# A change to a kernel

A Trainium2 kernel in Tile. Each change is traced through the code before it is run; then its result is given, and at the end why.

## The inputs

From the reference program:

~~~python
D_MODEL = 1024
BATCH = 1
SEQ = 2048
DEPTH = 1
DEC_BATCH = 8
DEC_SEQ = 8
PAST_LEN = 2048
PAGE_SIZE = 128
ATTN_WIDTH = D_MODEL // 2
POOL_WIDTH = D_MODEL - ATTN_WIDTH
HEAD_DIM = 64
N_HEADS = ATTN_WIDTH // HEAD_DIM
N_KV_HEADS = 2
GROUP = N_HEADS // N_KV_HEADS
WINDOW = 128
BLOCK = 128
ROPE_THETA = 10000.0
POOL_WINDOWS = (2, 4, 8, 16)
N_POOL_GROUPS = len(POOL_WINDOWS)
POOL_CG = POOL_WIDTH // N_POOL_GROUPS
POOL_BUF = max(POOL_WINDOWS) - 1
D_FF = 4 * D_MODEL
PLE_DIM = 256
EPS = 1e-6
Q_COLS = N_HEADS * HEAD_DIM
KV_COLS = N_KV_HEADS * HEAD_DIM
IN_COLS = Q_COLS + 2 * KV_COLS + POOL_WIDTH
NEG = -1e30
kernel_name = "hymba_pool_swa_sink_decoder_step"
_drawn_inputs = setup_inputs
def setup_inputs(seed: int = 0) -> dict:
    key = jax.random.key(seed)
    ks = jax.random.split(key, 24)
    f32 = jnp.float32
    nrm = lambda k, s: jax.random.normal(k, s, f32)
    gain = lambda k, n: 1.0 + 0.1 * nrm(k, (DEPTH, n))
    return {
        "x_prompt": nrm(ks[0], (BATCH, SEQ, D_MODEL)),
        "x_sample": nrm(ks[1], (DEC_BATCH, DEC_SEQ, D_MODEL)),
        "state_k": nrm(ks[2], (DEPTH, DEC_BATCH, WINDOW, N_KV_HEADS, HEAD_DIM)),
        "state_v": nrm(ks[3], (DEPTH, DEC_BATCH, WINDOW, N_KV_HEADS, HEAD_DIM)),
        "state_pool": nrm(ks[4], (DEPTH, DEC_BATCH, POOL_BUF, POOL_WIDTH)),
        "p_prompt": nrm(ks[5], (DEPTH, BATCH, SEQ, PLE_DIM)),
        "p_sample": nrm(ks[6], (DEPTH, DEC_BATCH, DEC_SEQ, PLE_DIM)),
        "w_in": nrm(ks[7], (DEPTH, D_MODEL, IN_COLS)) * D_MODEL ** -0.5,
        "attn_sinks": 0.5 * nrm(ks[8], (DEPTH, N_HEADS)),
        "pool_w": nrm(ks[9], (DEPTH, N_POOL_GROUPS, POOL_CG, POOL_CG)) * POOL_CG ** -0.5,
        "pool_scale": gain(ks[10], POOL_WIDTH),
        "g_attn_out": gain(ks[11], ATTN_WIDTH),
        "g_pool_out": gain(ks[12], POOL_WIDTH),
        "w_out": nrm(ks[13], (DEPTH, ATTN_WIDTH + POOL_WIDTH, D_MODEL)) * (ATTN_WIDTH + POOL_WIDTH) ** -0.5,
        "g_pre_mix": gain(ks[14], D_MODEL),
        "g_post_mix": gain(ks[15], D_MODEL),
        "g_pre_mlp": gain(ks[16], D_MODEL),
        "g_post_mlp": gain(ks[17], D_MODEL),
        "w_up": nrm(ks[18], (DEPTH, D_MODEL, D_FF)) * D_MODEL ** -0.5,
        "w_down": nrm(ks[19], (DEPTH, D_FF, D_MODEL)) * D_FF ** -0.5,
        "w_ple": nrm(ks[20], (DEPTH, PLE_DIM, D_MODEL)) * PLE_DIM ** -0.5,
        "w_ple_gate": nrm(ks[21], (DEPTH, D_MODEL, D_MODEL)) * D_MODEL ** -0.5,
        "b_ple_gate": 0.01 * nrm(ks[22], (DEPTH, D_MODEL)),
    }
def setup_inputs(seed=0):
    import zlib
    import numpy as np
    out = dict(_drawn_inputs(seed))
    spreads = {}
    factors = {'attn_sinks': 8.0, 'b_ple_gate': 57.55}
    for name, (base, spread) in spreads.items():
        noise = np.random.default_rng([zlib.crc32(name.encode()), seed]).standard_normal(out[name].shape)
        drawn = base * np.exp(spread * noise) if base else spread * noise
        out[name] = __import__('jax').numpy.asarray(drawn.astype(out[name].dtype))
    for name, factor in factors.items():
        out[name] = (out[name] * factor).astype(out[name].dtype)
    return out
~~~

## The kernel

This version passes the check below. Parts that the changes do not touch are left out, as marked.

~~~python
# ... lines 1 to 5 stand in the diff
from concourse import mybir
from concourse._compat import with_exitstack
F32 = mybir.dt.float32
F32R = mybir.dt.float32r
BF16 = mybir.dt.bfloat16
AF = mybir.ActivationFunctionType
ALU = mybir.AluOpType
PSUM = bass.MemoryType.PSUM
P = 128
D = 1024
SEQ = 2048
NDEC = 8
TDEC = 8
NS = NDEC * TDEC
PAST = 2048
WIN = 128
HD = 64
NH = 8
DFF = 4096
# ... lines 25 to 28 left out
NT = SEQ // P
# ... lines 30 to 33 left out
C_ICNT = C_SMASK + 2 * 192
C_HOT = C_ICNT + 64
C_COLS = C_HOT + 4
ORDER = "f f f f l f a f f p a f f f f f a f p f a f f l a a p"
ORDERW = "e a e f f l f f f f p a f f f e f a f f p a f f f f p a a l"
ORDER1 = "f a f f f l a f f f p f a f f f f f p l f a a a p"
# ... lines 40 to 45 stand in the diff
    c = np.zeros((P, C_COLS), np.float32)
    p = np.arange(P)[:, None]
    j = np.arange(256)[None, :]
    c[:, C_MASK : C_MASK + 256] = np.where((j > p) & (j <= p + P), 0.0, NEG)
    b4, t = p // 32, p % 8
    for q in range(2):
        o = C_SMASK + q * 192
        js = np.arange(P)[None, :]
        c[:, o : o + P] = np.where(js > t, 0.0, NEG)
        jn = np.arange(NS)[None, :]
        ok = (jn // TDEC == q * 4 + b4) & (jn % TDEC <= t)
        c[:, o + P : o + 192] = np.where(ok, 0.0, NEG)
    for g, w in enumerate(POOL_W):
# ... lines 59 to 70 left out
def trunk(ctx: ExitStack, tc: tile.TileContext, i: dict, o: dict):
    nc = tc.nc
    V, A, G, T, SY = nc.vector, nc.scalar, nc.gpsimd, nc.tensor, nc.sync
# ... lines 74 to 76 left out
    p_t = i["p_t"].rearrange("(k p) t -> p k t", p=P)
    w_in, w_out, w_up, w_down = (i[n][0] for n in ("w_in", "w_out", "w_up", "w_down"))
    w_ple, w_gate = i["w_ple"][0], i["w_ple_gate"][0]
    yp = o["y_prompt"][0]
    ys = o["y_sample"].rearrange("b t d -> (b t) d")
    def xrows(t):
        return xs if t < 0 else xp[t * P : (t + 1) * P]
    cp = ctx.enter_context(tc.tile_pool(name="cp", bufs=1))
    dp = ctx.enter_context(tc.tile_pool(name="dp", bufs=1, space=bass.MemoryType.DRAM))
    ident = cp.tile([P, P], F32, name="ident")
    G.memset(ident, 0.0)
    G.affine_select(out=ident, in_=ident, compare_op=ALU.not_equal, fill=1.0, base=0, pattern=[[-1, P]], channel_multiplier=1)
# ... lines 89 to 99 left out
    def queue(out, in_):
        tc.keep_in_program_order(SY.dma_start(out, in_))
    def lo_of(out, full, hi, eng=V):
        eng.tensor_tensor(out=out, in0=full, in1=hi.bitcast(F32), op=ALU.subtract)
    def mm3(ps, lhs, rhs, first, last):
        T.matmul(ps, lhs[0], rhs[0], start=first, stop=False)
        T.matmul(ps, lhs[0], rhs[1], start=False, stop=False)
        T.matmul(ps, lhs[1], rhs[0], start=False, stop=last)
    def rstd_of(pool, ss, n, dim, cols=1):
        r = pool.tile([P, cols], F32, tag="rst", bufs=6, name="rst")
        G.tensor_scalar(out=r[:n], in0=ss, scalar1=1.0 / dim, scalar2=EPS, op0=ALU.mult, op1=ALU.add)
        q = pool.tile([P, cols], F32, tag="rsq", bufs=6, name="rsq")
        G.tensor_tensor(out=q[:n], in0=r[:n], in1=mhalf[:n].to_broadcast([n, cols]) if cols > 1 else mhalf[:n], op=ALU.pow)
        return q
    def pool(stack, name, bufs=1, **k):
        return stack.enter_context(tc.tile_pool(name=name, bufs=bufs, reuse_waits="tile", **k))
    def halves(x):
        return x[:, 0:4], x[:, 4:8]
    class Ring:
        def __init__(self, stack, name, k, **how):
            self.name, self.n, self.stack, self.how = name, 0, stack, how
            self.slots = []
            self.more(k)
        def more(self, k, stack=None):
            for _ in range(k):
                self.slots.append(pool(stack or self.stack, f"{self.name}{len(self.slots)}", **self.how))
# ... lines 126 to 130 left out
        def tile(self, shape, dt, slot=None, **k):
            p = slot or self.slots[self.n % len(self.slots)]
            self.n += slot is None
            return p.tile(shape, dt, tag=self.name, bufs=1, name=self.name, **k)
# ... lines 135 to 138 left out
    def sumsq(few, src, n, junk):
        ss = few.tile([P, 1], F32, tag="ss", bufs=3, name="ss")
        A.activation(out=junk[:n], in_=src, func=AF.Square, accum_out=ss[:n])
        return rstd_of(few, ss[:n], n, D)
    def fold(into, ps, tag="y", bufs=2, rows=512):
        s = into.tile([P, 512], F32, tag=tag, bufs=bufs, name="fold", padded_shape=[P, rows])
        V.tensor_copy(s[:NS], ps[NS:])
        V.tensor_tensor(out=ps[:NS], in0=ps[:NS], in1=s[:NS], op=ALU.add)
    def mmt(t, ps, a, w, first, last, more=False):
# ... lines 148 to 150 left out
        both = (ps, a, w[0])
# ... lines 152 to 156 left out
    def split_into(dst, src, copy, eng=V):
        copy(out=dst[:, 0], in_=src)
        lo_of(dst[:, 1], src, dst[:, 0], eng)
    class Mixed:
        def __init__(self, stack):
            self.wo = [pool(stack, f"wo{k}") for k in range(8)]
            self.msp, self.mrp = pool(stack, "msp"), pool(stack, "mrp")
            self.early = pool(stack, "early")
            self.w, self.m, self.z = {}, {}, {}
# ... lines 166 to 179 left out
        def product(self, t, nh, bank, into=None):
# ... lines 181 to 183 left out
            pab = [bank.tile([P, 512], F32, tag="acc", name="pab") for _ in range(2)]
# ... lines 185 to 211 left out
    with ExitStack() as sa:
        sw = sa.enter_context(ExitStack())
        wp = sw.enter_context(tc.tile_pool(name="wp", bufs=1, reuse_waits="tile"))
        fp = sw.enter_context(tc.tile_pool(name="fp", bufs=2, reuse_waits="tile"))
        ca = sa.enter_context(tc.tile_pool(name="ca", bufs=1, side="right", reuse_waits="tile"))
        pa = sa.enter_context(tc.tile_pool(name="pa", bufs=2, side="right", reuse_waits="tile"))
        scp = sa.enter_context(tc.tile_pool(name="scp", bufs=2, space=PSUM))
        tr = sa.enter_context(tc.tile_pool(name="tr", bufs=2, space=PSUM))
# ... lines 220 to 223 left out
            ps = tr.tile([P, 4, P], F32, tag="tr", name="spin")
# ... lines 225 to 243 left out
        pw = ca.tile([P, 2, 4, P], F32R, name="pw")
        def load_w_in(k, part):
            c0, cw = (0, 768) if part == 0 else (768, 512)
            raw = over.pool.tile([P, cw], F32, tag="raw", bufs=9, name="raw", padded_shape=[P, 768])
# ... lines 248 to 253 left out
            raw, sc = (over.pool.tile([P, 512], F32, tag="raw", bufs=9, name="raw", padded_shape=[P, 768]) for _ in range(2))
# ... lines 255 to 270 left out
            xt = fp.tile([P, 8, P], F32, tag="xt", bufs=2, name="xt")
# ... lines 272 to 288 left out
            cs = fp.tile([P, 128], F32, tag="cs", bufs=2, name="cs")
            r0 = SEQ if t < 0 else t * P
            queue(cs[:n], i["rope"][r0 : r0 + n])
            junk = fp.tile([P, D], BF16, tag="junk", bufs=1, name="junk")
# ... lines 293 to 371 left out
                    ps = tr.tile([P, 4, P], F32R, tag="tr", name="trk")
# ... lines 373 to 383 left out
                        ps = tr.tile([P, 4, P], F32R, tag="tr", name="trq")
# ... lines 385 to 400 left out
                    d = dp.tile([NS, c], F32, name="fresh")
# ... lines 402 to 410 left out
                pr = over.pool.tile([P, 4, 256], F32, tag="pr", bufs=2, name="pr")
# ... lines 412 to 452 left out
            part = over.pool.tile([P, 4, P], F32, tag="part", bufs=1, name="part")
# ... lines 454 to 457 left out
                    ps = tr.tile([P, 4, P], F32, tag="tr", name="trp")
                    for hh in range(4):
                        T.transpose(ps[:, hh, :], pr[:, hh, kb * P : (kb + 1) * P], ident)
                    pt = over.pool.tile([P, 2, 4, P], F32R, tag="pt", bufs=3, name="pt")
# ... lines 462 to 487 left out
            ps = tr.tile([P, 4, P], F32, tag="tr", name="tru")
# ... lines 489 to 560 left out
            ps = tr.tile([P, 512], F32, tag="tr", name="trq")
# ... lines 562 to 616 left out
                pt = tr.tile([P, 2, 2, P], F32, tag="tr", name="trps")
# ... lines 618 to 634 left out
        over_s = tc.tile_pool(name="over_s", bufs=1, side="right", reuse_waits="tile")
# ... lines 636 to 679 left out
        last = iter(())
        for t in range(-1, NT):
# ... lines 682 to 690 left out
            if t < 0:
# ... lines 692 to 696 left out
                over.pool = sa.enter_context(tc.tile_pool(name="over_p", bufs=1, side="right", reuse_waits="tile"))
                run(f)
            else:
                e = split_w_out((t - 3) % 4, (t - 3) // 4) if 3 <= t < 11 else iter(())
                if t == NT - 1:
                    sw.close()
                    s2 = ctx.enter_context(ExitStack())
                    mixed = Mixed(s2)
                    bank = sw.enter_context(tc.tile_pool(name="first", bufs=2, space=PSUM, reuse_waits="tile"))
                    e = mixed.first(bank)
                order = {NT - 2: ORDER1, NT - 1: ORDER2}.get(t, ORDERW if 3 <= t < 11 else ORDER)
                weave(order, a=attention(t, kp, qT, mix, sq), p=p, f=f, l=last, e=e)
                last = finish(t, mix, sq)
        run(last)
        sw.close()
    with ExitStack() as sb:
        acc = pool(sb, "acc", 6, space=PSUM)
        trb = pool(sb, "trb", 2, space=PSUM)
        def pairs_of(tp):
            return (2 * tp, 2 * tp + 1) if tp >= 0 else (-1,)
        def wid(tp):
            return P if tp >= 0 else NS // 2
        def pieces(tp):
            at = tp * P if tp >= 0 else NT // 2 * P
            end, out = at + wid(tp), []
            c = at
            while c < end:
                n = min(end, (c // UP_N + 1) * UP_N) - c
                out.append((c // UP_N, c % UP_N, c - at, n))
                c += n
            return out
        N_BLOCKS = (SEQ + NS) // 2 // UP_N
        A11, A12, A22, S1, S2, S3, S4 = range(7)
        hfd = [dp.tile([P, 7, 4, UP_N], F32, name=f"hfd{b}") for b in range(N_BLOCKS)]
# ... lines 731 to 736 stand in the diff
            eng.tensor_tensor(out=s[:, 2], in0=a11, in1=a21, op=ALU.subtract)
            eng.tensor_tensor(out=s[:, 3], in0=a12, in1=s[:, 1], op=ALU.subtract)
        s2r = sb.enter_context(ExitStack())
        with s2:
            p2 = pool(s2r, "p2", side="right")
            gpost, gmlp = rows_of(p2, "g_post_mix"), rows_of(p2, "g_pre_mlp")
            def mix_out(t, nh):
                if t not in mixed.z:
                    mixed.z[t] = p2.tile([P, D], F32, tag="z", bufs=2, name="z")
                    mixed.load(t)
                for _ in mixed.product(t, nh, acc, p2):
                    pass
            added = {}
            def first_residual(t):
                n = tn(t)
                z = mixed.z[t]
                xt = p2.tile([P, D], F32, tag="xt", bufs=2, name="xt")
                SY.dma_start(xt[:n], xrows(t))
                rs = sumsq(p2, z[:n], n, p2.tile([P, D], BF16, tag="junk", bufs=1, name="junk"))
# ... lines 756 to 758 left out
                rs = sumsq(p2, xt[:n], n, z)
# ... lines 760 to 765 left out
                    ps = trb.tile([P, 4, P], F32, tag="tr", name="trx")
# ... lines 767 to 810 left out
        def products(rounds):
            last = []
            for quads in rounds:
# ... lines 814 to 824 left out
                last = quads
            for q in last:
                q.end()
        with ExitStack() as s3:
# ... lines 829 to 844 left out
            def load_ops(b, ks=OPS):
                o7 = {}
                for k in ks:
                    f = sp3.tile([P, 4, UP_N], F32)
                    SY.dma_start(f, hfd[b][:, k])
                    o7[k] = ops[PLACES[b][OPS.index(k)]].tile([P, 2, 4, UP_N], F32R)
                    split_into(o7[k], f, A.copy)
                return o7
            def space():
                operands(NT // 2 - 1, *late_h)
                s2r.close()
# ... lines 856 to 861 stand in the diff
                def rows(dst, r, c):
                    c0 = j * 256 + c * P
                    SY.dma_start(dst, w_up[r * 512 : (r + 1) * 512, c0 : c0 + P].rearrange("(k p) f -> p k f", p=P))
                def put(src):
                    g = g3.tile([P, 2, 4, P], F32R)
                    split_into(g, src, A.copy)
                    return g
                def diff(t, x, y):
                    V.tensor_tensor(out=t, in0=x, in1=y, op=ALU.subtract)
                rows(b11, 0, 0)
                if b == 0:
                    rows(t3, 0, 1)
# ... lines 874 to 886 left out
            class UpQuad:
                def __init__(self, b, j, o7, w):
                    self.b, self.j, self.o7, self.w = b, j, o7, w
                def begin(self):
                    self.r = p3.tile([P, 2, 2, UP_N], F32, tag="r", bufs=2, name="r")
                    if self.ahead:
                        self.ahead()
                def bank(self):
                    return acc.tile([P, 512], F32, tag="acc", name="up")[:, :UP_N]
                def product(self, ps, op, k, fresh):
                    a, w = self.o7[op], self.w[k]
                    for c in range(4):
                        l = (w[:, 0, c], w[:, 1, c])
                        r = (a[:, 0, c], a[:, 1, c])
                        st = fresh and c == 0
                        T.matmul(ps, l[0], r[0], start=st, stop=False, skip_group_check=not fresh)
                        T.matmul(ps, l[0], r[1], start=False, stop=False, skip_group_check=not fresh)
                        T.matmul(ps, l[1], r[0], start=False, stop=c == 3, skip_group_check=not fresh)
                def snap(self, ps):
                    s = p3.tile([P, UP_N], F32, tag="snap", bufs=4, name="snap")
                    with tc.high_priority():
                        A.copy(out=s, in_=ps)
                    return s
                def out(self, ps, s, h, c):
                    t = p3.tile([P, UP_N], F32, tag="t", bufs=2, name="t")
                    with tc.high_priority():
                        V.tensor_tensor(out=t, in0=ps, in1=s, op=ALU.add)
                        V.scalar_tensor_tensor(out=self.r[:, c, h], in0=t, scalar=0.0, in1=t, op0=ALU.max, op1=ALU.mult)
                def p1(self):
                    self.x = self.bank()
                    self.product(self.x, A11, 0, True)
                    self.s1 = self.snap(self.x)
                def p2(self):
                    y = self.bank()
                    self.product(y, A12, 1, True)
                    self.out(y, self.s1, 0, 0)
                def p6(self):
                    self.product(self.x, S2, 2, False)
                    self.s2 = self.snap(self.x)
                def p7(self):
                    self.z = self.bank()
                    self.product(self.z, S3, 3, True)
                def p5(self):
                    self.product(self.x, S1, 4, False)
                    self.out(self.z, self.snap(self.x), 1, 1)
                def end(self):
# ... lines 933 to 940 left out
                    for tp in range(-1, NT // 2):
                        for blk, off, c0, n in pieces(tp):
                            if blk == self.b:
                                dst = ffd[tp][:, 2 * self.j : 2 * self.j + 2, :, c0 : c0 + n].rearrange("p c h n -> p (c h) n")
                                SY.dma_start(dst, r[:, :, off : off + n])
            def up_rounds():
                todo = [(b, j) for b in range(N_BLOCKS) for j in range(DFF // 256)]
# ... lines 948 to 951 left out
                def begin(k):
                    if k < len(rounds):
                        coming[k] = up_weights(*todo[k])
                        next(coming[k])
# ... lines 956 to 963 left out
                sp3.slots.append(sp_late.slots[0])
                sp3.n = 1
                o7s[0].update(load_ops(0, OPS[5:]))
# ... lines 967 to 969 left out
                behind = {
                    0: {"p6": late_first, "p5": lambda: residual_late(1)},
                    1: {"p6": turn_late, "p5": turn_late},
                    2: {"p2": space},
                }
                for k, r in enumerate(rounds):
# ... lines 976 to 981 stand in the diff
                        q.ahead, q.then = None, {}
                    quads[-1].ahead = ahead
                    quads[-1].then = behind.get(k, {})
                    yield quads
# ... lines 986 to 992 stand in the diff
        raws.how = {}
        raws.more(1)
        turned8 = Ring(sb, "ms", 3)
        def wtile(src):
# ... lines 997 to 1035 stand in the diff
                def quarter(k, c):
                    rows = w_down[g * 512 : (g + 1) * 512, c * 512 : (c + 1) * 512].rearrange("(j k p) f -> k p j f", k=2, p=P)
                    q = raws.tile([P, 2, 512], F32)
                    load = SY.dma_start(q, rows[k])
                    if g > 0:
                        tc.keep_in_program_order(load)
                    return q
                def diff(t, x, y):
                    tc.keep_in_program_order(G.tensor_tensor(out=t, in0=x, in1=y, op=ALU.subtract))
                    return t
                b11, b21 = quarter(0, 0), quarter(1, 0)
                yield wtile(b11)
                yield wtile(b21)
                b12, b22 = quarter(0, 1), quarter(1, 1)
                t1 = diff(b11, b12, b11)
                t2 = diff(raws.tile([P, 2, 512], F32), b22, t1)
# ... lines 1052 to 1073 left out
            class DownQuad:
                def __init__(self, g, tp, o7, w):
                    self.g, self.tp, self.o7, self.w = g, tp, o7, w
                def begin(self):
                    if self.ahead:
                        self.ahead()
                def bank(self):
                    return acc.tile([P, 512], F32, tag="acc", name="dn")
                def product(self, ps, op, k, fresh):
                    m, c0, step = self.o7[op]
                    w = self.w[k]
                    for j in range(2):
                        l = (m[:, 0, c0 + step * j], m[:, 1, c0 + step * j])
                        r = (w[:, 0, j], w[:, 1, j])
                        T.matmul(ps, l[0], r[0], start=fresh and j == 0, stop=False, skip_group_check=not fresh)
                        T.matmul(ps, l[0], r[1], start=False, stop=False, skip_group_check=not fresh)
                        T.matmul(ps, l[1], r[0], start=False, stop=j == 1, skip_group_check=not fresh)
                def add(self, ps, h, c, first=False):
# ... lines 1092 to 1097 left out
                def p1(self):
                    self.x = self.bank()
                    self.product(self.x, A11, 0, True)
                    self.add(self.x, 0, 0, True)
                def p2(self):
                    y = self.bank()
                    self.product(y, A12, 1, True)
                    self.add(y, 0, 0)
                def p6(self):
                    self.product(self.x, S2, 2, False)
                    self.add(self.x, 1, 0, True)
                def p7(self):
                    self.z = self.bank()
                    self.product(self.z, S3, 3, True)
                def p5(self):
                    self.product(self.x, S1, 4, False)
                    self.add(self.x, 1, 1, True)
                    self.add(self.z, 1, 1)
                def end(self):
                    self.product(self.x, S4, 5, False)
# ... lines 1118 to 1123 stand in the diff
                m = few.tile([P, 4, P], F32R, tag="mss", bufs=1, name="mss")
                A.copy(out=m[:, :, :NS], in_=fr)
                lo_of(m[:, :, NS:], fr, m[:, :, :NS])
                return m
            def sample_down(g, w, m):
                def add(ps, c, first):
                    z = zs[-1][:, c * 512 : (c + 1) * 512]
                    with tc.high_priority():
                        if first and g == 0:
                            A.copy(out=z, in_=ps)
                        else:
                            V.tensor_tensor(out=z, in0=ps, in1=z, op=ALU.add)
                def product(ps, odd, wk, first, last, more=False):
                    for j in range(2):
                        mmt(-1, ps, m[:, 2 * j + odd], (wk[:, 0, j], wk[:, 1, j]), first and j == 0, last and j == 1, more)
                x, y = (acc.tile([P, 512], F32, tag="acc", name="dn") for _ in range(2))
# ... lines 1140 to 1146 left out
            def fold_sample():
                z = zs[-1]
                for c in range(2):
                    ns = slice(c * 512, c * 512 + 512)
                    s = few.tile([P, 512], F32, tag="mss", bufs=1, name="fold")
                    V.tensor_copy(s[:NS], z[NS:, ns])
                    V.tensor_tensor(out=z[:NS, ns], in0=z[:NS, ns], in1=s[:NS], op=ALU.add)
            def down_quads():
                n_groups, n_pairs = DFF // 512, NT // 2
                todo = [(g, tp) for g in range(n_groups) for tp in range(n_pairs)]
                ws = {0: list(down_weights(0))}
                held, coming = {0: ff_operands(0, 0)}, {}
                def quad(k):
                    g, tp = todo[k]
                    q = DownQuad(g, tp, held.pop(k), ws[g])
                    def ahead():
# ... lines 1163 to 1165 left out
                        if g == 1 and tp == 7:
                            queue(o["new_k_sample"][0, :, : WIN - TDEC], i["state_k"][0, :, TDEC:])
                            queue(o["new_v_sample"][0, :, : WIN - TDEC], i["state_v"][0, :, TDEC:])
                            queue(o["new_pool_sample"][0, :, : HALO - TDEC], i["state_pool"][0, :, TDEC:])
                        if tp == 0:
                            coming[-1] = sample_operands(g)
                        if tp == 2:
                            sample_down(g, ws[g], coming[-1])
                        if g + 1 < n_groups:
                            if tp >= 2:
                                w = ws.setdefault(g + 1, [])
                                w += islice(coming.setdefault(g + 1, down_weights(g + 1)), 2 if tp == 7 else 1)
                        else:
# ... lines 1179 to 1188 stand in the diff
                for k in range(n - 2):
                    q = quad(k)
                    if k == n - 3:
                        q.then = {"p2": lambda: held.update({n - 1: ff_operands(*todo[n - 1])})}
# ... lines 1193 to 1258 stand in the diff
    ("new_k_prompt", (1, 1, WIN, 2, HD)),
    ("new_v_prompt", (1, 1, WIN, 2, HD)),
    ("new_pool_prompt", (1, 1, HALO, 512)),
    ("new_k_sample", (1, NDEC, WIN, 2, HD)),
    ("new_v_sample", (1, NDEC, WIN, 2, HD)),
    ("new_pool_sample", (1, NDEC, HALO, 512)),
]
_INS = [
    "x_prompt", "x_sample", "state_k", "state_v", "state_pool", "p_prompt", "p_sample", "w_in", "attn_sinks", "pool_w",
    "pool_scale", "g_attn_out", "g_pool_out", "w_out", "g_pre_mix", "g_post_mix", "g_pre_mlp", "g_post_mlp", "w_up",
    "w_down", "w_ple", "w_ple_gate", "b_ple_gate",
# ... lines 1270 to 1297 left out
~~~

## The check

Each version is built for the chip and then run in the instruction-level simulator with its race detector on. The run must end, and the outputs must be finite and agree with the reference within bounds. A version can fail by a data race, a semaphore race, a deadlock, NaN or inf, wrong values, a read of memory that it has not written, or a refusal by the build. The simulator fills memory that was never written with NaN and refuses most reads of bytes that still belong to an earlier tile. Tile gives a tile its slot at its first write; tiles of one tag take their slots in the order in which the code first writes them, while other ready work may be reordered; a deadlock over slots is found when the kernel is built. The race detector takes semaphore waits and drains, with what follows from them, as order. Queue order serves between TensorE's matmuls and transposes, except in the row-tile case below; on another engine it does not order a compute instruction's write after an earlier compute instruction's read, whatever the distance. It also counts as data races, when nothing orders them, two engines on one PSUM bank and 32-partition quadrant, reads included; two matmuls from different row tiles of one tiling mode into one bank and quadrant; and two Pool instructions in which different Q7 cores both read or both write the same 16 partitions, the cores being counted from each operand's start partition. A wait on an engine's compute instruction covers its earlier compute instructions. Most reads of SBUF or PSUM bytes last written under another tensor's name are refused, padding included.

## Change 1, to the kernel above

~~~diff
--- before.py
+++ after.py
@@ -1,5 +1,5 @@
 from contextlib import ExitStack, nullcontext
-from itertools import islice, zip_longest
+from itertools import cycle, islice, zip_longest
 import numpy as np
 import concourse.bass as bass
 import concourse.tile as tile
@@ -40,6 +40,8 @@
 ORDER2 = "e a p l a a e l a p e a e p e e"
 ORDER0 = "f a f a a p a a p a a f f f a f p f"
 UP_N = 352
+SPILLED = (1, 2, 3, 4, 5)
+GATE_ORDER = (0, 6, 7, 1, 2, 3, 4, 5)
 def tn(t):
     return NS if t < 0 else P
 def constant_table():
@@ -731,6 +733,9 @@
         ffd = {tp: dp.tile([P, DFF // P, 2, wid(tp)], F32, name=f"ffd{tp + 1}") for tp in range(-1, NT // 2)}
         upt = [dp.tile([P, 4, 4, P], F32, name=f"upt{j}") for j in range(DFF // 256)]
         x1d = {t: dp.tile([P, D], F32, name=f"x1d{t + 1}") for t in range(-1, NT)}
+        gwd = [[dp.tile([P, 2, 2, 512], F32, name=f"gwd{k}{u}") for u in range(2)] for k in range(7)]
+        pld = {tp: [dp.tile([P, 2, 512], F32, name=f"pld{tp + 1}{k}") for k in range(2)] for tp in range(-1, NT // 2)}
+        zd = {tp: dp.tile([P, 2, D], F32, name=f"zd{tp}") for tp in SPILLED}
         def a_sums(eng, s, a11, a12, a21, a22):
             eng.tensor_tensor(out=s[:, 0], in0=a21, in1=a22, op=ALU.add)
             eng.tensor_tensor(out=s[:, 1], in0=s[:, 0], in1=a11, op=ALU.subtract)
@@ -856,6 +861,73 @@
                 for n in ("x0", "x1"):
                     ops[n] = Ring(s3, n, 1)
                 g3.first(3)
+            def gate_sums(st):
+                gw = pool(st, "gw")
+                for c in range(4):
+                    raw = gw.tile([P, 7, 512], F32, tag="raw", bufs=1, name="graw")
+                    b11, b21, t2, t3, t1, b22, t4 = (raw[:, k] for k in range(7))
+                    for dst, r, h in ((b11, 0, 0), (t3, 0, 1), (b22, 1, 1), (b21, 1, 0)):
+                        SY.dma_start(dst, w_gate[r * 512 + c * P : r * 512 + c * P + P, h * 512 : h * 512 + 512])
+                    yield
+                    for t, x, y in ((t1, t3, b11), (t2, b22, t1), (t3, b22, t3), (t4, b21, t2)):
+                        G.tensor_tensor(out=t, in0=x, in1=y, op=ALU.subtract)
+                    yield
+                    for k in range(7):
+                        w = gw.tile([P, 2, 512], F32R, tag="w", bufs=1, name="gw")
+                        split_into(w, raw[:, k], A.copy)
+                        yield
+                        SY.dma_start(gwd[k][c // 2][:, :, c % 2], w.bitcast(F32))
+            def embeddings(st):
+                ep = pool(st, "ep")
+                todo = [(nh, t) for nh in range(2) for t in range(-1, NT)]
+                raw, split, out = {}, {}, {}
+                def load(k):
+                    if k < len(todo):
+                        t = todo[k][1]
+                        n, c0 = tn(t), t * P if t >= 0 else SEQ
+                        raw[k] = ep.tile([P, 2, P], F32, tag="pt", bufs=2, name="pt")
+                        SY.dma_start(raw[k][:, :, :n], p_t[:, :, c0 : c0 + n])
+                def part(k):
+                    if k < len(todo):
+                        n = tn(todo[k][1])
+                        split[k] = ep.tile([P, 2, 2, P], F32R, tag="pe", bufs=2, name="pe")
+                        split_into(split[k][:, :, :, :n], raw.pop(k)[:, :, :n], A.copy)
+                def store(k):
+                    if k in out:
+                        nh, t = todo[k]
+                        h = t % 2 if t >= 0 else 0
+                        SY.dma_start(pld[t // 2][nh ^ h][: tn(t), h], out.pop(k)[: tn(t)])
+                load(0)
+                for k, (nh, t) in enumerate(todo):
+                    if t < 0:
+                        w = ep.tile([P, 2, 2, 512], F32R, tag="w", bufs=1, name="pw")
+                        for c in range(2):
+                            r = ep.tile([P, 512], F32, tag="raw", bufs=1, name="pr")
+                            SY.dma_start(r, w_ple[c * P : c * P + P, nh * 512 : nh * 512 + 512])
+                            yield
+                            split_into(w[:, :, c], r, A.copy)
+                            yield
+                    if k == 0:
+                        part(0)
+                        load(1)
+                        yield
+                    load(k + 2)
+                    part(k + 1)
+                    n = tn(t)
+                    pe = split.pop(k)
+                    ps = trb.tile([P, 512], F32, tag="tr", name="pl")
+                    for c in range(2):
+                        mm3(ps[:n], (pe[:, 0, c, :n], pe[:, 1, c, :n]), (w[:, 0, c], w[:, 1, c]), c == 0, c == 1)
+                    out[k] = ep.tile([P, 512], F32, tag="pl", bufs=2, name="plo")
+                    A.mul(out=out[k][:n], in_=ps[:n], mul=0.5)
+                    store(k - 1)
+                    yield
+                store(len(todo) - 1)
+            def beside():
+                for what in (gate_sums, embeddings):
+                    with ExitStack() as st:
+                        yield from what(st)
+            aside = beside()
             def up_weights(b, j):
                 raw = raw3.tile([P, 7, 4, P], F32)
                 b11, b21, b22, t2, t3, t1, t4 = (raw[:, k] for k in range(7))
@@ -976,6 +1048,8 @@
                     quads = [UpQuad(*r[0], o7s[r[0][0]], held.pop(k))]
                     def ahead(k=k, b=r[-1][0], j=r[-1][1]):
                         begin(1) if k == 0 else prepare(k + 1)
+                        for _ in islice(aside, 2 if k > 2 else 0):
+                            pass
                         if j == DFF // 256 - 2 and b + 1 < N_BLOCKS:
                             o7s[b + 1] = load_ops(b + 1)
                     for q in quads:
@@ -986,7 +1060,15 @@
             products(up_rounds())
         raws = Ring(sb, "raws", 4, side="right")
         zp = pool(sb, "zp", side="right")
-        zs = {t: zp.tile([P, D], F32, name=f"z{t + 1}") for t in range(-1, NT)}
+        zs = {-1: zp.tile([P, D], F32, name="zsample")}
+        zr = Ring(sb, "z", NT // 2, side="right")
+        zr.how = {}
+        pair_rows = {}
+        def rows_at(tp, slot):
+            z = pair_rows[tp] = zr.tile([P, 2, D], F32, slot=zr.slots[slot])
+            zs.update({2 * tp: z[:, 0], 2 * tp + 1: z[:, 1]})
+        for tp in range(NT // 2):
+            rows_at(tp, tp)
         few = pool(sb, "few")
         wr = Ring(sb, "wr", 10)
         wr.slots = [wr.slots[k] for k in (4, 5, 6, 0, 1, 2, 3, 7, 8, 9)]
@@ -997,39 +1079,46 @@
             w = wr.tile([P, 2, 2, 512], F32R)
             split_into(w, src, A.copy)
             return w
-        def gate_unit(load):
-            raw = raws.tile([P, 2, 512], F32)
-            queue(raw, load.rearrange("(k p) f -> p k f", p=P))
-            return wtile(raw)
-        wgs, wps = {}, {}
-        def gate_weights():
-            for nh in range(2):
-                ns = slice(nh * 512, nh * 512 + 512)
-                for u in range(4):
-                    wgs[u, nh] = gate_unit(w_gate[u * 256 : (u + 1) * 256, ns])
-                    yield
-                wps[nh] = gate_unit(w_ple[:, ns])
-                yield
-        gate_loads = gate_weights()
+        def whole(ring, k, shape=(P, 2, 8, P), dt=F32R):
+            return ring.tile(list(shape), dt, slot=ring.slots[k])
+        wg = {}
+        def gate_units(*places):
+            for p in places:
+                k, u = divmod(len(wg), 2)
+                w = wr.tile([P, 2, 2, 512], F32R) if p is None else whole(*p, (P, 2, 2, 512))
+                SY.dma_start(w.bitcast(F32), gwd[k][u])
+                wg[k, u] = w
         gpost = None
-        def second_residual(t):
-            m = turned8.tile([P, 2, 8, P], F32R)
+        opd = {}
+        def second_rows(t, junk):
             n = tn(t)
             z = zs[t]
-            xt = raws.tile([P, D], F32)
+            xt = raws.tile([P, D], F32, slot=raws.slots[0])
             SY.dma_start(xt[:n], x1d[t][:n])
-            rs = sumsq(few, z[:n], n, m.rearrange("p a c n -> p (a c n)")[:, :D])
+            rs = sumsq(few, z[:n], n, junk)
             V.scalar_tensor_tensor(out=z[:n], in0=z[:n], scalar=rs[:n], in1=gpost[:n], op0=ALU.mult, op1=ALU.mult)
-            V.tensor_tensor(out=z[:n], in0=xt[:n], in1=z[:n], op=ALU.add)
+            G.tensor_tensor(out=z[:n], in0=xt[:n], in1=z[:n], op=ALU.add)
+        def turn_rows(t, put):
+            n = tn(t)
             for j in range(2):
                 ps = trb.tile([P, 4, P], F32, tag="tr", name="trx")
                 for c in range(4):
-                    T.transpose(ps[:, c, :n], z[:n, (4 * j + c) * P : (4 * j + c + 1) * P], ident[:n, :n])
-                js = slice(4 * j, 4 * j + 4)
-                lo = m[:, 1, js] if t >= 0 else m[:, 0, js, NS:]
-                A.copy(out=m[:, 0, js, :n], in_=ps[:, :, :n])
-                lo_of(lo, ps[:, :, :n], m[:, 0, js, :n])
-            return m
+                    T.transpose(ps[:, c, :n], zs[t][:n, (4 * j + c) * P : (4 * j + c + 1) * P], ident[:n, :n])
+                put(slice(4 * j, 4 * j + 4), ps[:, :, :n])
+        def gate_sum_operands(tp, h, s, s23, s14, a22):
+            (a11, a12), (a21, b22) = halves(h[:, 0]), halves(h[:, 1])
+            s1, s2 = next(s), next(s)
+            G.tensor_tensor(out=s1, in0=a21, in1=b22, op=ALU.add)
+            G.tensor_tensor(out=s2, in0=s1, in1=a11, op=ALU.subtract)
+            split_into(s23[:, :, 0:4], s2, A.copy)
+            split_into(s14[:, :, 0:4], s1, A.copy)
+            s3 = next(s)
+            G.tensor_tensor(out=s3, in0=a11, in1=a21, op=ALU.subtract)
+            split_into(s23[:, :, 4:8], s3, A.copy)
+            G.tensor_tensor(out=s2, in0=a12, in1=s2, op=ALU.subtract)
+            split_into(s14[:, :, 4:8], s2, A.copy)
+            split_into(a22, b22, A.copy)
+            opd[tp] |= {S2: (s23, 0), S3: (s23, 4), S1: (s14, 0), S4: (s14, 4), A22: (a22, 0)}
         with ExitStack() as s4:
             p4 = pool(s4, "p4")
             def down_weights(g):
@@ -1118,6 +1207,8 @@
                     self.add(self.x, 0, 1, True)
                     self.product(self.z, A22, 6, False)
                     self.add(self.z, 1, 0)
+                    if self.g == DFF // 512 - 1 and self.tp in SPILLED:
+                        SY.dma_start(zd[self.tp], pair_rows[self.tp])
             def sample_operands(g):
                 fr = p4.tile([P, 4, NS], F32, tag="s", bufs=1, name="frs", padded_shape=[P, 4, 256])
                 SY.dma_start(fr, ffd[-1][:, 4 * g : 4 * g + 4].rearrange("p c h n -> p c (h n)"))
@@ -1179,10 +1270,21 @@
                             if tp == 1:
                                 gpost = raws.tile([P, D], F32, slot=raws.slots.pop())
                                 SY.dma_start(gpost, i["g_post_mlp"].to_broadcast([P, D]))
-                            if 2 <= tp <= 4:
-                                next(gate_loads)
+                            if 1 <= tp <= 3:
+                                gate_units(None)
                             if tp == 3:
                                 fold_sample()
+                            if tp in (2, 3):
+                                second_rows(tp - 2, whole(raws, 2, (P, D), F32))
+                            if tp == 4:
+                                first_h.append(whole(zr, 1, (P, 2, 8, P), F32))
+                                t1 = whole(zr, 2)
+                                opd[0] = {A11: (t1, 0), A12: (t1, 4)}
+                                turn_rows(0, lambda js, ps: A.copy(out=first_h[0][:, 0, js], in_=ps))
+                                split_into(t1, first_h[0][:, 0], A.copy)
+                                second_rows(-1, whole(raws, 2, (P, D), F32))
+                            if tp == 5:
+                                turn_rows(1, lambda js, ps: A.copy(out=first_h[0][:, 1, js], in_=ps))
                     q.ahead, q.then = ahead, {}
                     return q
                 n = len(todo)
@@ -1193,66 +1295,203 @@
                     yield [q]
                 q, r = quad(n - 2), quad(n - 1)
                 q.ahead = r.ahead = None
-                def more(k, tile=None):
-                    for _ in islice(gate_loads, k):
-                        pass
-                    if tile is not None:
-                        normed[tile] = second_residual(tile)
-                r.then = {"p2": lambda: more(2, 0), "p6": lambda: more(1), "p7": lambda: more(1), "p5": lambda: more(1)}
+                def sums():
+                    gate_units((zr, 5))
+                    s = (whole(raws, k, (P, 2, 4, P), F32)[:, j] for k in (1, 0) for j in range(2))
+                    gate_sum_operands(0, first_h[0], s, whole(zr, 3), whole(zr, 4), whole(raws, 2, (P, 2, 4, P)))
+                    gate_units((zr, 1), (turned8, 1), None)
+                def sample():
+                    m = whole(raws, 3, (P, 8, P))
+                    opd[-1] = m
+                    def put(js, ps):
+                        A.copy(out=m[:, js, :NS], in_=ps)
+                        lo_of(m[:, js, NS:], ps, m[:, js, :NS])
+                    turn_rows(-1, put)
+                    gate_units(None)
+                r.then = {"p2": sums, "p6": lambda: gate_units(None), "p7": sample, "p5": lambda: gate_units(None, None)}
                 yield [q, r]
-            normed = {}
+            first_h = []
             products(down_quads())
+            gate_units((turned8, 2), None, None)
         with ExitStack() as s5:
             p5 = pool(s5, "p5")
-            def embedding(t):
-                n = tn(t)
-                c0 = t * P if t >= 0 else SEQ
-                pt = p5.tile([P, 2, P], F32, tag="pt", bufs=2, name="pt")
-                SY.dma_start(pt[:, :, :n], p_t[:, :, c0 : c0 + n])
-                pe = p5.tile([P, 2, 2, P], F32R, tag="pe", bufs=2, name="pe")
-                split_into(pe[:, :, :, :n], pt[:, :, :n], A.copy)
-                return pe
             bgate = rows_of(p5, "b_ple_gate")
-            order = [0, 1, -1, *range(2, NT)]
-            pes = [embedding(t) for t in order[:2]]
-            for _ in gate_loads:
-                pass
-            def gate(t, m, pe, end):
-                n = tn(t)
-                def embed(nh):
-                    pl = acc.tile([P, 512], F32, tag="acc", name="pl")
-                    wp = wps[nh]
+            places = cycle([(turned8, 0), (zr, 2), (zr, 3), (zr, 4)])
+            pl_places = [1]
+            def small_sums():
+                while True:
+                    yield p5.tile([P, 4, P], F32, tag="s", bufs=2, name="s")
+            h5 = {}
+            def next_rows(tp, k):
+                second_rows(2 * tp + k, few.tile([P, D], BF16, tag="mss", bufs=1, name="junk"))
+            def next_turn(tp, k):
+                if k == 0:
+                    h5[tp] = p5.tile([P, 2, 8, P], F32, tag="h", bufs=1, name="h")
+                h = h5[tp]
+                turn_rows(2 * tp + k, lambda js, ps: A.copy(out=h[:, k, js], in_=ps))
+                if k == 0:
+                    t1 = whole(*next(places))
+                    opd[tp] = {A11: (t1, 0), A12: (t1, 4)}
+                    split_into(t1, h[:, 0], A.copy)
+            def next_sums(tp):
+                s23, s14 = whole(*next(places)), whole(*next(places))
+                gate_sum_operands(tp, h5.pop(tp), small_sums(), s23, s14, whole(raws, 2, (P, 2, 4, P)))
+            def embedded(tp, k):
+                pl = whole(raws, pl_places[0], (P, 2, 512), F32)
+                pl_places.append(pl_places.pop(0))
+                n = tn(-1) if tp < 0 else P
+                SY.dma_start(pl[:n], pld[tp][k][:n])
+                return pl
+            class GateQuad:
+                def __init__(self, tp, end):
+                    self.tp, self.last = tp, end
+                def begin(self):
+                    self.pl = [embedded(self.tp, 0), None]
+                def bank(self):
+                    return acc.tile([P, 512], F32, tag="acc", name="pg")
+                def product(self, ps, op, k, fresh, cs=slice(0, 512)):
+                    m, c0 = opd[self.tp][op]
+                    for c in range(4):
+                        w = wg[k, c // 2]
+                        l = (m[:, 0, c0 + c], m[:, 1, c0 + c])
+                        r = (w[:, 0, c % 2, cs], w[:, 1, c % 2, cs])
+                        T.matmul(ps[:, cs], l[0], r[0], start=fresh and c == 0, stop=False, skip_group_check=not fresh)
+                        T.matmul(ps[:, cs], l[0], r[1], start=False, stop=False, skip_group_check=not fresh)
+                        T.matmul(ps[:, cs], l[1], r[0], start=False, stop=c == 3, skip_group_check=not fresh)
+                def bias(self, c):
+                    return bgate[:, c * 512 : c * 512 + 512]
+                def place(self):
+                    return p5.tile([P, 512], F32, tag="y", bufs=5, name="y")
+                def snap(self, ps):
+                    s = self.place()
+                    with tc.high_priority():
+                        A.copy(out=s, in_=ps)
+                    G.tensor_tensor(out=s, in0=s, in1=self.bias(0), op=ALU.add)
+                    return s
+                def plus(self, out, ps, s):
+                    with tc.high_priority():
+                        V.tensor_tensor(out=out, in0=ps, in1=s, op=ALU.add)
+                def out(self, h, c, y, cs=slice(0, 512)):
+                    t = 2 * self.tp + h
+                    oc = slice(c * 512 + cs.start, c * 512 + cs.stop)
+                    y = y[:, cs]
+                    A.activation(out=y, in_=y, func=AF.Tanh, scale=0.5)
+                    V.scalar_tensor_tensor(out=y, in0=y, scalar=1.0, in1=self.pl[h ^ c][:, h, cs], op0=ALU.add, op1=ALU.mult)
+                    V.tensor_tensor(out=y, in0=y, in1=zs[t][:, oc], op=ALU.add)
+                    SY.dma_start(yp[t * P : t * P + P, oc], y)
+                def p1(self):
+                    self.x = self.bank()
+                    self.product(self.x, A11, 0, True)
+                    self.s1 = self.snap(self.x)
+                def p2(self):
+                    y = self.bank()
+                    self.product(y, A12, 1, True)
+                    self.plus(self.s1, y, self.s1)
+                    self.out(0, 0, self.s1)
+                def p6(self):
+                    self.product(self.x, S2, 2, False)
+                    self.s2 = self.snap(self.x)
+                def p7(self):
+                    self.z = self.bank()
+                    self.product(self.z, S3, 3, True)
+                def p5(self):
+                    self.product(self.x, S1, 4, False)
+                    y = self.place()
+                    self.plus(y, self.x, self.bias(1))
+                    self.plus(y, self.z, y)
+                    self.out(1, 1, y)
+                    self.pl[1] = embedded(self.tp, 1)
+                def end(self):
+                    self.product(self.x, S4, 5, False)
+                    y = self.place()
+                    self.plus(y, self.x, self.bias(1))
+                    self.out(0, 1, y)
+                    step = 256 if self.last else 512
+                    for c0 in range(0, 512, step):
+                        cs = slice(c0, c0 + step)
+                        self.product(self.z, A22, 6, False, cs)
+                        self.plus(self.s2[:, cs], self.z[:, cs], self.s2[:, cs])
+                        self.out(1, 0, self.s2, cs)
+            class GateSample(GateQuad):
+                def __init__(self):
+                    self.tp, self.last = -1, False
+                def product(self, ps, at, k, first, last, more=False):
+                    for c in range(4):
+                        w = wg[k, c // 2]
+                        mmt(-1, ps, opd[-1][:, at + c], (w[:, 0, c % 2], w[:, 1, c % 2]), first and c == 0, last and c == 3, more)
+                def fold_out(self, y, c):
+                    f = self.place()
+                    V.tensor_copy(f[:NS], y[NS:])
+                    V.tensor_tensor(out=y[:NS], in0=y[:NS], in1=f[:NS], op=ALU.add)
+                    y = y[:NS]
+                    G.tensor_tensor(out=y, in0=y, in1=self.bias(c)[:NS], op=ALU.add)
+                    oc = slice(c * 512, c * 512 + 512)
+                    A.activation(out=y, in_=y, func=AF.Tanh, scale=0.5)
+                    V.scalar_tensor_tensor(out=y, in0=y, scalar=1.0, in1=self.pl[c][:NS, 0], op0=ALU.add, op1=ALU.mult)
+                    V.tensor_tensor(out=y, in0=y, in1=zs[-1][:NS, oc], op=ALU.add)
+                    SY.dma_start(ys[:, oc], y)
+                def copied(self, ps):
+                    s = self.place()
+                    with tc.high_priority():
+                        A.copy(out=s, in_=ps)
+                    return s
+                def p1(self):
+                    self.x = self.bank()
+                    self.product(self.x, 0, 0, True, True)
+                    self.s1 = self.copied(self.x)
+                def p2(self):
+                    y = self.bank()
+                    self.product(y, 4, 1, True, True)
+                    self.plus(self.s1, y, self.s1)
+                    self.fold_out(self.s1, 0)
+                def p6(self):
+                    self.product(self.x, 0, 4, False, False, True)
+                def p7(self):
+                    self.product(self.x, 4, 5, False, True, True)
+                    self.pl[1] = embedded(-1, 1)
+                    self.fold_out(self.copied(self.x), 1)
+                    pl_places.append(3)
+                def p5(self):
+                    pass
+                def end(self):
+                    pass
+            def gate_rounds():
+                q = GATE_ORDER
+                n = len(q)
+                x2 = {0: 0, 1: 6, 2: 7}
+                def load(i):
+                    x2[i] = x2[i - 3]
+                    rows_at(q[i], x2[i])
+                    SY.dma_start(pair_rows[q[i]], zd[q[i]])
+                def both(tp):
                     for k in range(2):
-                        mm3(pl[:n], (pe[:, 0, k, :n], pe[:, 1, k, :n]), (wp[:, 0, k], wp[:, 1, k]), k == 0, k == 1)
-                    return pl
-                for nh in range(2):
-                    cw = 256 if end and nh == 1 else 512
-                    if cw == 256:
-                        pl = embed(nh)
-                    for c0 in range(0, 512, cw):
-                        cs = slice(c0, c0 + cw)
-                        oc = slice(nh * 512 + c0, nh * 512 + c0 + cw)
-                        pg = acc.tile([P, 512], F32, tag="acc", name="pg")[:, :cw]
-                        for k in range(8):
-                            wk = wgs[k // 2, nh]
-                            a = (m[:, 0, k], m[:, 1, k]) if t >= 0 else m[:, 0, k]
-                            mmt(t, pg, a, (wk[:, 0, k % 2, cs], wk[:, 1, k % 2, cs]), k == 0, k == 7)
-                        if t < 0:
-                            fold(p5, pg)
-                        if cw == 512:
-                            pl = embed(nh)
-                        y = p5.tile([P, 512], F32, tag="y", bufs=2, name="y")[:n, :cw]
-                        V.tensor_tensor(out=y, in0=pg[:n], in1=bgate[:n, oc], op=ALU.add)
-                        A.activation(out=y, in_=y, func=AF.Tanh, scale=0.5)
-                        V.scalar_tensor_tensor(out=y, in0=y, scalar=1.0, in1=pl[:n, cs], op0=ALU.add, op1=ALU.mult)
-                        V.scalar_tensor_tensor(out=y, in0=y, scalar=0.5, in1=zs[t][:n, oc], op0=ALU.mult, op1=ALU.add)
-                        yr = ys if t < 0 else yp[t * P : (t + 1) * P]
-                        SY.dma_start(yr[:, oc], y)
-            for k, t in enumerate(order):
-                pe = pes[k] if k < 2 else embedding(t)
-                if k + 1 < len(order):
-                    normed[order[k + 1]] = second_residual(order[k + 1])
-                gate(t, normed.pop(t), pe, k + 1 == len(order))
+                        next_rows(tp, k)
+                for i, tp in enumerate(q):
+                    quad = GateQuad(tp, i == n - 1)
+                    if i == 0:
+                        quad.then = {
+                            "p2": lambda: next_rows(q[1], 0),
+                            "p6": lambda: next_rows(q[1], 1),
+                            "p5": lambda: next_turn(q[1], 0),
+                        }
+                        yield [quad]
+                        quad = GateSample()
+                        quad.then = {"p2": lambda: next_turn(q[1], 1), "p6": lambda: next_sums(q[1]), "p5": lambda: both(q[2])}
+                        yield [quad]
+                        continue
+                    def p2(i=i):
+                        if i + 2 < n:
+                            load(i + 2)
+                        if i + 1 < n:
+                            next_turn(q[i + 1], 0)
+                    quad.then = {"p2": p2}
+                    if i + 1 < n:
+                        quad.then["p6"] = lambda i=i: next_turn(q[i + 1], 1)
+                        quad.then["p7"] = lambda i=i: next_sums(q[i + 1])
+                    if i + 2 < n:
+                        quad.then["p5"] = lambda i=i: both(q[i + 2])
+                    yield [quad]
+            products(gate_rounds())
 _OUTS = [
     ("y_prompt", (1, SEQ, D)),
     ("y_sample", (NDEC, TDEC, D)),
~~~

### Trace

1. The hunks in the diff's order:
- `cycle` is imported; `SPILLED` and `GATE_ORDER` are added.
- DRAM tiles `gwd` (7x2), `pld` (9x2) and `zd` (5) are added.
- `gate_sums`, `embeddings` and `beside` are added; pools `gw` and `ep`, PSUM tag `tr`.
- `ahead` in `up_rounds` draws two steps of `aside` when `k > 2`.
- `zs` becomes one sample tile plus the ring `zr` of 8 slots, each `[P, 2, D]`.
- `gate_unit` and `gate_weights` go; `whole`, `gate_units`, `second_rows`, `turn_rows` and `gate_sum_operands` come in. They use `raws`, `zr`, `wr` and `turned8`.
- `DownQuad.end` stores `zd` for spilled pairs.
- The last group's `ahead` loads gate weights, forms residual rows and turns pair 0.
- `more` is replaced by `sums` and `sample`, hung on the last quad.
- Stage 5 becomes `GateQuad`, `GateSample` and `gate_rounds`.

2. Imports and constants: `GATE_ORDER` is (0, 6, 7, 1, 2, 3, 4, 5), a permutation of 8 pairs. The pairs not in `SPILLED` are 0, 6 and 7, which are the keys of `x2 = {0: 0, 1: 6, 2: 7}`. These agree.

3. Gate weights: does the algebra match the activation sums? `raw` holds b11, b21, t2, t3, t1, b22, t4, with b12 loaded in `t3`. The operations give t1 = b12 - b11, t2 = b22 - t1, t3 = b22 - b12, t4 = b21 - t2. `t1` reads `t3` before `t3` is overwritten. With S1 = a21 + a22, S2 = S1 - a11, S3 = a11 - a21 and S4 = a12 - S2, the seven products form the Winograd scheme, with the sign of t4 folded in. For the sample, x is a11·b11, then adds a11·t1 and a12·b22, giving the second column half. The values are right.

4. Does `aside` finish before its results are read? `gate_sums` yields 4 x (2 + 7) = 36 times. `embeddings` yields 2 x 2 x 2 + 1 + 34 = 43 times. That is 79. `N_BLOCKS` is 2112 / 2 / 352 = 3, so 48 pairs of (b, j). The list building of rounds is left out; with one pair a round, k from 3 to 47 draws 90 steps, which covers 79. `gwd` and `pld` are then written in full, and `pld` rows follow `tn(t)` in the store and the read alike. The weight store after each last `yield` is drawn by the next step.

5. Are there as many places as gate weights? Fourteen units are needed. The calls give 3 (tp 1 to 3), then `(zr, 5)` for 1, then `(zr, 1)`, `(turned8, 1)` and one `None` for 3, then 1, 1, 2 and 3, which is 14. The `None` ones number 3 + 1 + 1 + 1 + 2 + 2 = 10, the size of `wr`. Slots 1 and 2 of `zr` are reused from tp 4 on, after pairs 1 and 2 were stored to `zd` in their `end`; slot 5 is taken beside pair 7, after pair 5. The counts close.

6. Engine legality: `second_rows` and `gate_sum_operands` put `G.tensor_tensor` on SBUF tiles only. `snap` copies PSUM through `A` before `G` adds the bias. The Trainium skill's PSUM page says GpSimd cannot touch PSUM, and none of these operands is there.

7. `sums` supplies scratch to `gate_sum_operands`. The line is `s = (whole(raws, k, (P, 2, 4, P), F32)[:, j] for k in (1, 0) for j in range(2))`. The element expression of a generator is evaluated at every item drawn, so `whole` runs for (1, 0), (1, 1) and (0, 0). Each run reaches `p.tile(shape, dt, tag=self.name, bufs=1, ...)` in `Ring.tile`. Does that give two halves of one tile, as the `[:, j]` suggests? It does not: there are separate tiles, X for (1, 0) and Y for (1, 1), both in pool `raws.slots[1]`, same tag, with one buffer. Each is 4096 bytes per partition, and the slot holds just one.

8. The users are followed. `s1, s2 = next(s), next(s)` makes s1 = X[:, 0] and s2 = Y[:, 1]. The first instruction, `G.tensor_tensor(out=s1, in0=a21, in1=b22, ...)`, writes X, which takes the slot once the earlier `raws` tile there is released. The second, `G.tensor_tensor(out=s2, in0=s1, in1=a11, ...)`, is the first write of Y and also a read of X. Y gets a slot only when X is released, and X's release follows all accesses of X. This instruction is one of those accesses. It therefore waits for a release that waits for it.

9. Could another order loosen it? After it, `split_into(s14[:, :, 0:4], s1, A.copy)` reads X twice more, by `A.copy` and by `lo_of` on `V`. Those also precede X's release, and reordering them ahead still leaves the self-dependence of the second instruction. Disjoint halves do not help, since the pool hands out whole slots and a tile owns all of its slot. Could slot 1 have another pool behind it? `raws` has 4 slots plus one from `more(1)`, and `gpost` pops the last, so indices 0 to 3 remain, each a pool whose tile is requested with `bufs=1`. Nothing frees X.

10. The stage 5 path is compared: `small_sums` allocates from tag `s` with `bufs=2`. There s1 and s2 hold both buffers, and s3 takes s1's buffer after its two splits, which come earlier in the code. That path advances, so the cycle is peculiar to `sums`.

11. `sums` certainly runs: `r.then = {"p2": sums, ...}` belongs to the last quad, yielded by `yield [q, r]`, and `products` invokes the `then` entries (lines partly left out; the replaced `more` hung there too).

12. Remaining places, briefly. `few` tag `mss` holds 2048 bytes in each use, [P, 1024] BF16 or 512 float32. Stage 5's p5 holds about 4 + 4 + 8 + 10 = 26 KiB; the total in that stage cannot be formed from the printed lines, while `zs` keeps its 68 KiB. `DownQuad.end` stores the pair tile after its last add, tracked by tile.

13. Weighing: the arithmetic, weight places and spill order close. The slot cycle in `sums`, X against Y in the single buffer of `raws.slots[1]`, stands on every schedule and is found when the kernel is built, before any simulation. A space refusal remains only a small possibility. The forecast is a deadlock over slots.

Verdict before the run: it deadlocks (chance of passing: 4 in 100).

### Result

The version deadlocked.

~~~text
DeadlockException: Deadlock detected!
Tile z_20048 (needed by I-20049, InstDMACopy from kernel.py::1465) is waiting for a slot of tag 'z' (without tag= or offset=, a tile's tag is its name) of pool 'z0' (bufs=1); all of that tag's slots are held by z_14679.
Tile z_19621 (needed by I-19622, InstDMACopy from kernel.py::1089) is waiting for a slot of tag 'z' (without tag= or offset=, a tile's tag is its name) of pool 'z1' (bufs=1); all of that tag's slots are held by z_19375.
Tile z_20240 (needed by I-20241, InstDMACopy from kernel.py::1465) is waiting for a slot of tag 'z' (without tag= or offset=, a tile's tag is its name) of pool 'z6' (bufs=1); all of that tag's slots are held by z_14685.
Tile z_20432 (needed by I-20433, InstDMACopy from kernel.py::1465) is waiting for a slot of tag 'z' (without tag= or offset=, a tile's tag is its name) of pool 'z7' (bufs=1); all of that tag's slots are held by z_14686.
Tile raws_19605 (needed by I-19607, InstTensorTensor from kernel.py::1112) is waiting for a slot of tag 'raws' (without tag= or offset=, a tile's tag is its name) of pool 'raws1' (bufs=1); all of that tag's slots are held by raws_19604.
Tile raws_20145 (needed by I-20146, InstDMACopy from kernel.py::1343) is waiting for a slot of tag 'raws' (without tag= or offset=, a tile's tag is its name) of pool 'raws3' (bufs=1); all of that tag's slots are held by raws_19657.
Tile raws_19952 (needed by I-19968, InstTensorCopy from kernel.py::160) is waiting for a slot of tag 'raws' (without tag= or offset=, a tile's tag is its name) of pool 'raws2' (bufs=1); all of that tag's slots are held by raws_19603.
Tile h_20050 (needed by I-20056, InstTensorCopy from kernel.py::1331) is waiting for a slot of tag 'h' (without tag= or offset=, a tile's tag is its name) of pool 'p5' (bufs=1); all of that tag's slots are held by h_19848.
[cut]
~~~

## Trying a fix

Steps 7 to 9 found this fault. In the message, raws_19605 is Y, wanted by the InstTensorTensor I-19607 at line 1112, and raws_19604 is X, which holds the single buffer of pool raws1. Each place has to be requested once, and its two halves taken from that tile.

~~~diff
--- before.py
+++ after.py
@@ -1298,5 +1298,5 @@
                 def sums():
                     gate_units((zr, 5))
-                    s = (whole(raws, k, (P, 2, 4, P), F32)[:, j] for k in (1, 0) for j in range(2))
+                    s = (w[:, j] for k in (1, 0) for w in [whole(raws, k, (P, 2, 4, P), F32)] for j in range(2))
                     gate_sum_operands(0, first_h[0], s, whole(zr, 3), whole(zr, 4), whole(raws, 2, (P, 2, 4, P)))
                     gate_units((zr, 1), (turned8, 1), None)
~~~

`whole` now runs once per place, so s1 and s2 are halves of one tile in `raws.slots[1]` and s3 comes from `raws.slots[0]` after its earlier `xt`. The second instruction waits for no release of its own input. The waits on z1, raws2, raws3 and h look like followers of this one. No space is added. Stage 5 has not run yet, and the cut list or the left-out order in `products` may hide another fault. Chance of passing: 80 in 100.

The patched version produced NaN or inf.

~~~text
NonfiniteError: pld00_5571 has 32768 nan elements, 50%
~~~

### A second try, on top of the first

The slot deadlock is gone: the build ended, and the run now shows a second fault that it hid. The named tile `pld00` is `pld[-1][0]`, the sample's first half of the embedding product. In `store`, every t < 0 has h = 0, so only `[:64, 0]` of it is ever written. Yet `embedded(-1, 0)` copies `pld[tp][k][:n]`, with n = 64: 64 x 2 x 512 = 65536 elements, of which the 32768 of index 1 hold NaN, the 50% of the message. `embedded(-1, 1)` has the same slip on `pld01`, through the same line. `fold_out` uses index 0 alone, so the copy has to take one row block for the sample and both for a pair. Filling index 1 would store values that nothing uses. Both indices of each pair's `pld`, both of each `gwd` and the whole of `zd` are written.

~~~diff
--- before.py
+++ after.py
@@ -1341,5 +1341,6 @@
                 pl_places.append(pl_places.pop(0))
                 n = tn(-1) if tp < 0 else P
-                SY.dma_start(pl[:n], pld[tp][k][:n])
+                hs = 1 if tp < 0 else 2
+                SY.dma_start(pl[:n, :hs], pld[tp][k][:n, :hs])
                 return pl
             class GateQuad:
~~~

The sample's copies now read only what `store` wrote, in both column halves, and `self.pl[c][:NS, 0]` reads only what they bring. Pairs still copy both indices, and `out` finds them at `[h ^ c][:, h]`, as stored. No tile or wait order is added. The risk left is in what ran after this load: a race or wrong values in stage 5, though its products and places recount well. Chance of passing: 84 in 100.

The patched version passed the check.

The passing run confirms that the copy of the sample's unwritten index 1 was the remaining fault and that the single request per place builds; the patched version was not run on a chip. The patch cures both faults and gives up no part of the change. The sample's outputs use index 0 alone, so the second edit removes a read that the check refuses and alters no value that an output uses. Both edits ran together only in the last run. That the z1, raws2, raws3 and h waits were followers is borne out by the first try's build.

## Why change 1 failed

The deciding rule comes from the statement of the check: a tile takes its slot at its first write. The release that frees the slot follows all accesses of the old tile. Where a tag has one buffer, no access of the tile that holds it may therefore be, or depend on, the instruction that first writes the next tile of that tag.

The second fault falls under the check's rule on memory never written, which the simulator fills with NaN. A copy out of a DRAM tile has to keep to the part that was stored, in every dimension and not only in rows.

Before the change, `second_residual` requested one `xt` from `raws` per call and took no scratch halves from `raws`. The embedding product stayed in the PSUM tile `pl`, computed and read over the same `[:n]` rows, so no half of a pair could be missing.

On a chip. The build stops while the instructions are being ordered, so no program exists and nothing reaches a chip.

The trace in hindsight. Steps 7 and 8 decided the deadlock, and the doubt of step 9, whether anything else could free X, is settled by the message.

Step 4 is false in "`gwd` and `pld` are then written in full": for `pld[-1]` the store fills index 0 of the first 64 rows alone, and the read takes both indices. The first try's run stopped on exactly that. The step's remark that the rows follow `tn(t)` on both sides is true, but it compares no other dimension.

Step 2 is false in "which are the keys of `x2`": the keys 0, 1 and 2 are positions in `GATE_ORDER`, and 0, 6 and 7 are the values, the `zr` slots of those pairs. Its conclusion that the constants agree stands.

The 90 draws in step 4 rested on left-out round building, and step 11 partly on left-out lines of `products`. The patched version passed with both unchanged. The counts 79, 14, 10, 4096 bytes and 26 KiB recount correctly.

To carry over. When scratch tiles are handed out by a generator, count how many times the allocating call runs, and check whether the instruction that first writes a tile of a single-buffer tag also uses the tile still holding that slot, or must come before a use of it. When a result goes through DRAM, compare the store and the load in every dimension, the sample's odd shape included.
